# A change to a kernel

A Trainium2 kernel in Tile. Each change is traced through the code before it is run; then its result is given, and at the end why.

## The inputs

From the reference program:

~~~python
D_MODEL = 1024
BATCH = 1
SEQ = 1024
DEPTH = 2
HEAD_DIM = 64
D_MIX = D_MODEL
N_Q_HEADS = 8
N_KV_HEADS = 2
GQA_GROUP = N_Q_HEADS // N_KV_HEADS
ATTN_W = N_Q_HEADS * HEAD_DIM
KV_W = N_KV_HEADS * HEAD_DIM
N_SG_HEADS = 4
SG_W = N_SG_HEADS * HEAD_DIM
SG_CHUNK = 128
N_CONV_GROUPS = 4
CONV_W = N_CONV_GROUPS * HEAD_DIM
CONV_K = 3
D_FF = 2816
Q_BLOCK = 128
GRID_W = 64
ROPE_THETA = 10000.0
AXIS_DIM = HEAD_DIM // 2
EPS = 1e-6
PROJ_SPLITS = (ATTN_W, KV_W, KV_W, SG_W, SG_W, CONV_W, CONV_W, CONV_W)
PROJ_W = sum(PROJ_SPLITS)
kernel_name = "hybrid_parallel_heads_encoder"
_drawn_inputs = setup_inputs
def setup_inputs(seed: int = 0) -> dict:
    key = jax.random.key(seed)
    ks = jax.random.split(key, 16)
    f32 = jnp.float32
    nrm = lambda k, shape, s: jax.random.normal(k, shape, f32) * s
    res_scale = (2.0 * DEPTH) ** -0.5
    return {
        "x": jax.random.normal(ks[0], (BATCH, SEQ, D_MODEL), f32),
        "norm1_g": 1.0 + nrm(ks[1], (DEPTH, D_MODEL), 0.02),
        "w_in": nrm(ks[2], (DEPTH, D_MODEL, PROJ_W), D_MODEL ** -0.5),
        "q_norm_g": 1.0 + nrm(ks[3], (DEPTH, HEAD_DIM), 0.02),
        "k_norm_g": 1.0 + nrm(ks[4], (DEPTH, HEAD_DIM), 0.02),
        "sg_norm_g": 1.0 + nrm(ks[5], (DEPTH, SG_W), 0.02),
        "sg_w": nrm(ks[6], (DEPTH, N_SG_HEADS, SG_CHUNK, SG_CHUNK), 0.5 * SG_CHUNK ** -0.5),
        "sg_b": 1.0 + nrm(ks[7], (DEPTH, N_SG_HEADS, SG_CHUNK), 0.1),
        "conv_w": nrm(ks[8], (DEPTH, CONV_K, CONV_W), CONV_K ** -0.5),
        "w_out": nrm(ks[9], (DEPTH, D_MIX, D_MODEL), D_MIX ** -0.5 * res_scale),
        "norm2_g": 1.0 + nrm(ks[10], (DEPTH, D_MODEL), 0.02),
        "ffn_w_up": nrm(ks[11], (DEPTH, D_MODEL, 2 * D_FF), D_MODEL ** -0.5),
        "ffn_conv_w": nrm(ks[12], (DEPTH, CONV_K, 2 * D_FF), CONV_K ** -0.5),
        "ffn_w_down": nrm(ks[13], (DEPTH, D_FF, D_MODEL), D_FF ** -0.5 * res_scale),
    }
def setup_inputs(seed=0):
    import zlib
    import numpy as np
    out = dict(_drawn_inputs(seed))
    spreads = {}
    factors = {'norm1_g': 3.778,
     'q_norm_g': 32.478,
     'k_norm_g': 34.12,
     'sg_norm_g': 40.319,
     'norm2_g': 18.286,
     'sg_b': 4.008}
    for name, (base, spread) in spreads.items():
        noise = np.random.default_rng([zlib.crc32(name.encode()), seed]).standard_normal(out[name].shape)
        drawn = base * np.exp(spread * noise) if base else spread * noise
        out[name] = __import__('jax').numpy.asarray(drawn.astype(out[name].dtype))
    for name, factor in factors.items():
        out[name] = (out[name] * factor).astype(out[name].dtype)
    return out
~~~

## The kernel

This version passes the check below. Parts that the changes do not touch are left out, as marked.

~~~python
from contextlib import ExitStack
import concourse.bass as bass
import concourse.tile as tile
from concourse import mybir
from concourse._compat import with_exitstack
from concourse.masks import make_identity
F32 = mybir.dt.float32
F32R = mybir.dt.float32r
AF = mybir.ActivationFunctionType
ALU = mybir.AluOpType
AX = mybir.AxisListType
P = 128
D = 1024
NT = 1024
NB = NT // P
KC = D // P
DFF = 2816
NFF = DFF // P
EPS = 1e-6
C_K, C_SU, C_CB, C_CC, C_CX = 512, 768, 1280, 1536, 1792
FILL = (4.0, 1.5, 3.0)
TAIL = 1
LAG = 2
SLOTS = (0, 1, 3, 4)
QSLOT = 5
CHUNKS = (3, 4, 4)
DW = (
    ("E3", "E4", "E8", "W3", "E1", "E2"), ("H4", "H2"),
    ("E3", "E4", "E8", "W3", "E1", "E2", "E0", "E6"),
)
DA = ("H5", "H3")
DRING = (
    "W1", "W4", "Z0", "Z1", "G0", "G2", "G3", "W2", "W5", "G4", "G1", "G5", "E5", "E7", "E9",
    "G6", "G7", "W0",
)
D_LO = "vvp"
FREE = (0, 6)
D_LO0 = "pvpvpvpvpvpv"
D_T = "p"
D_SUM = "vvvv"
UPRING = ("E0", "E1", "E2", "E6", "E7", "E9", "G6", "G7", "E5")
GK = "W0"
assert 2 * sum(CHUNKS) == NFF
WO_RAW = ("E5", "G1", "G0", "W1")
WO_H = "aaaa"
WO_L = "vpvp"
PRE = 16.0
CW0 = ("E8", "E1", "W0")
KVLEAD = 1
SGB = 3
QT0 = KVLEAD + 7
CWE = ("p", "p")
MANUAL = {mybir.EngineType.DVE, mybir.EngineType.Pool, mybir.EngineType.Activation}
class Trunk:
    def __init__(self, ctx, tc, ins, out):
        self.tc, self.nc, self.out = tc, tc.nc, out
        self.i = ins
        nc = self.nc
        self.sb = ctx.enter_context(tc.tile_pool(name="sb", bufs=1))
        self.sm = ctx.enter_context(tc.tile_pool(name="sm", bufs=1))
        self.ps = ctx.enter_context(
            tc.tile_pool(name="ps", bufs=2, space=bass.MemoryType.PSUM)
        )
        self.n = 0
        self.ident = self.sm.tile([P, P], F32, tag="ident", name="ident")
        make_identity(nc, self.ident)
        self.identr = self.sm.tile([P, P], F32R, tag="identr", name="identr")
        nc.vector.tensor_copy(self.identr, self.ident)
        self.mhalf = self.sm.tile([P, 8], F32, tag="mhalf", name="mhalf")
        nc.gpsimd.memset(self.mhalf, -0.5)
        self.accn = 0
        self.splitn = 0
    def name(self, s):
        self.n += 1
        return f"{s}_{self.n}"
    def slot(self, tag, shape, dt=F32):
        return self.sb.tile([P] + list(shape), dt, tag=tag, name=self.name(tag))
    def S(self, tag, shape=(1024,), dt=F32):
        return self.slot(tag, shape, dt)
    def small(self, tag, shape, dt=F32, bufs=2):
        return self.sm.tile(list(shape), dt, tag=tag, bufs=bufs, name=self.name(tag))
    def big(self, dt=F32):
        return self.ps.tile([P, 1024], dt, tag="big", bufs=2, name=self.name("big"))
    def acc(self, kind=None, dt=F32):
        if kind is None:
            kind = ("pa", "po", "pa", "pf")[self.accn % 4]
            self.accn += 1
        return self.ps.tile(
            [P, 512], dt, tag=kind, bufs=2 if kind == "pa" else 1, name=self.name(kind)
        )
    def copy(self, eng, out, in_):
        nc = self.nc
        if eng == "a":
            nc.scalar.activation(out, in_, AF.Copy)
        elif eng == "v":
            nc.vector.tensor_copy(out, in_)
        else:
            nc.gpsimd.tensor_scalar(
                out=out, in0=in_, scalar1=1.0, scalar2=1.0, op0=ALU.mult, op1=ALU.mult
            )
    def split(self, h, l, src, eh, el):
        self.copy(eh, h, src)
        e = self.nc.vector if el == "v" else self.nc.gpsimd
        e.tensor_tensor(out=l, in0=src, in1=h.bitcast(F32), op=ALU.subtract)
    def rstd(self, ss, n, width=1, tag=""):
        ms = self.small("ms" + tag, [P, width], bufs=2)
        self.nc.gpsimd.tensor_scalar(
            out=ms, in0=ss, scalar1=1.0 / n, scalar2=EPS, op0=ALU.mult, op1=ALU.add
        )
        r = self.small("rs" + tag, [P, width], bufs=3)
        self.nc.gpsimd.tensor_tensor(out=r, in0=ms, in1=self.mhalf[:, 0:width], op=ALU.pow)
        return r
    def mm3(self, out, lh, ll, rh, rl, start, stop):
        mm = self.nc.tensor.matmul
        mm(out, lh, rh, start=start, stop=False)
        mm(out, lh, rl, start=False, stop=False)
        mm(out, ll, rh, start=False, stop=stop)
    def wpiece(self, src, raw, h, l, eh="p", el="p"):
        sh = list(src.shape[1:])
        w = self.S(raw, sh)
        self.nc.sync.dma_start(w, src)
        th, tl = self.S(h, sh, F32R), self.S(l, sh, F32R)
        self.split(th, tl, w, eh, el)
        return th, tl
    def consts(self, L):
        nc, i = self.nc, self.i
        raw = self.S("W4", [2, P])
        nc.gpsimd.memset(raw, 0.0)
        fw = i["ffn_conv_w"][L]
        for k in range(2):
            nc.sync.dma_start(
                raw[44 * k : 44 * k + 44, 0, :], fw[k].rearrange("(m c) -> m c", c=P)
            )
        nc.sync.dma_start(raw[0:44, 1, :], fw[2].rearrange("(m c) -> m c", c=P))
        nc.sync.dma_start(
            raw[88:94, 0, :], i["conv_w"][L].rearrange("k (j c) -> (k j) c", c=P)
        )
        nc.sync.dma_start(raw[94:98, 0, :], i["sg_b"][L])
        pt = self.acc()
        for j in range(2):
            nc.tensor.transpose(pt[:, j * P : (j + 1) * P], raw[:, j, :], self.ident)
# ... lines 142 to 148 left out
        gs = self.small("gs", [P, 384], bufs=1)
        nc.sync.dma_start(gs[:, 0:64], i["q_norm_g"][L].partition_broadcast(P))
        nc.sync.dma_start(gs[:, 64:128], i["k_norm_g"][L].partition_broadcast(P))
        nc.sync.dma_start(gs[:, 128:384], i["sg_norm_g"][L].partition_broadcast(P))
        self.gs = gs
    def fcw(self, m, k):
        if m >= NFF:
            return self.csth[:, k, m - NFF : m - NFF + 1]
        o = (0, 44, 128)[k] + m
        return self.cst[:, o : o + 1]
    def ropetabs(self):
        nc = self.nc
        cs = self.S("W4", [2, 8, 64])
        nc.sync.dma_start(cs[:, 0], self.i["cos_tab"].rearrange("(b p) c -> p b c", p=P))
        nc.sync.dma_start(cs[:, 1], self.i["sin_tab"].rearrange("(b p) c -> p b c", p=P))
        res = []
        for n, tag in ((0, "Z0"), (1, "Z1")):
# ... lines 166 to 175 left out
            gv = g.rearrange("p (x s f) -> p x s f", x=2, s=2)
            tv = t[:, 1].rearrange("p b (x s f) -> p b x s f", x=2, s=2)
            sv = cs[:, 1].rearrange("p b (x s f) -> p b x s f", x=2, s=2)
            for x in range(2):
                for s in range(2):
                    nc.vector.tensor_tensor(
                        out=tv[:, :, x, s, :],
                        in0=sv[:, :, x, s, :],
                        in1=gv[:, x, 1 - s, :].unsqueeze(1).to_broadcast([P, 8, 16]),
# ... lines 185 to 188 left out
    def load_g(self, g, tag):
        t = self.slot(tag, [D])
        self.nc.sync.dma_start(t, g.partition_broadcast(P))
        return t
    def alloc_hT(self):
        tags = [p[hl] for hl in range(2) for p in self.hreg]
        return [self.slot(t, [KC, 512], F32R) for t in tags]
    def norm_a(self, b, xt, g, tags):
        nc = self.nc
        xs = self.S(tags[b % 2])
        ss = self.small("ss", [P, 1], bufs=4)
        nc.scalar.activation(xs, xt, AF.Square, accum_out=ss)
        r = self.rstd(ss, D, tag="x")
        nc.vector.scalar_tensor_tensor(
            out=xs, in0=xt, scalar=r, in1=g, op0=ALU.mult, op1=ALU.mult
        )
        return xs
    def norm_b(self, b, xs, hT):
# ... lines 207 to 212 left out
        h, l = hT[b // 4], hT[2 + b // 4]
        s = slice((b % 4) * P, (b % 4 + 1) * P)
        pv = pt.rearrange("p (k t) -> p k t", k=KC)
        self.nc.scalar.activation(h[:, :, s], pv, AF.Copy)
        nc.vector.tensor_tensor(
            out=l[:, :, s], in0=pv, in1=h[:, :, s].bitcast(F32), op=ALU.subtract
        )
    def hblk(self, hT, b, k):
        s = slice((b % 4) * P, (b % 4 + 1) * P)
        return hT[b // 4][:, k, s], hT[2 + b // 4][:, k, s]
    def tok_mm(self, acc, hT, b, W, kper):
        for k in range(KC):
            lh, ll = self.hblk(hT, b, k)
            wh, wl = W[k // kper]
            self.mm3(acc, lh, ll, wh[:, k % kper, :], wl[:, k % kper, :], k == 0, k == KC - 1)
    def chan_mm_steps(self, acc, hT, half, W):
        wh, wl = W
        mm = self.nc.tensor.matmul
        for k in range(KC):
            h, l = hT[half][:, k, :], hT[2 + half][:, k, :]
            for j, (a, b) in enumerate(((wh, h), (wh, l), (wl, h))):
                mm(acc, a[:, k, :], b, start=k + j == 0, stop=k == KC - 1 and j == 2)
                if k < KC - 1 or j < 2:
                    yield
    def chan_mm(self, acc, hT, half, W):
        wh, wl = W
        for k in range(KC):
            self.mm3(
                acc, wh[:, k, :], wl[:, k, :], hT[half][:, k, :], hT[2 + half][:, k, :],
                k == 0, k == KC - 1,
            )
    def w_cols(self, L, c0, n):
        return self.i["w_in"][L][:, c0 : c0 + n].rearrange("(k p) c -> p k c", p=P)
    def load_wsv(self, L, js=range(4)):
        v = self.w_cols(L, C_SU, 512)
        raws = ("E8", "E9", "G6", "W0") if L == 0 else ("E8", "E9", "E8", "E9")
        for j in js:
            self.wsv[j] = self.wpiece(
                v[:, 2 * j : 2 * j + 2, :], raws[j], f"E{j}", f"E{4 + j}",
                *(("a", "v") if L == 0 and j % 2 == 0 else ("p", "p")),
            )
    def susv(self, L, b, hT):
# ... lines 255 to 271 left out
    def load_sgw(self, L):
        nc = self.nc
        ws = self.S("W4", [4, P])
        nc.sync.dma_start(ws, self.i["sg_w"][L].rearrange("h p q -> p h q"))
        pt = self.acc()
        for h in range(4):
            nc.tensor.transpose(pt[:, h * P : (h + 1) * P], ws[:, h, :], self.ident)
        t = self.S("W2", [2, 4, P], F32R)
        pv = pt.rearrange("p (h q) -> p h q", h=4)
        nc.scalar.activation(t[:, 0], pv, AF.Copy)
        nc.vector.tensor_tensor(out=t[:, 1], in0=pv, in1=t[:, 0].bitcast(F32), op=ALU.subtract)
        self.wst = t
    def sg_half(self, half):
        nc = self.nc
        for h in range(4):
            acc = self.acc()
            av = acc[:, 0:256].rearrange("p (n c) -> p n c", c=64)
            cs = slice(h * 64, h * 64 + 64)
            self.mm3(
                av, self.wst[:, 0, h, :], self.wst[:, 1, h, :],
# ... lines 292 to 298 left out
        B = self.S(("E2", "W2")[half], [2, 512])
# ... lines 300 to 308 left out
    def conv3(self, t, u, w):
        nc = self.nc
        nc.scalar.activation(t, u, AF.Copy, scale=w[1])
        nc.vector.scalar_tensor_tensor(
            out=t[:, 1:NT], in0=u[:, 0 : NT - 1], scalar=w[0], in1=t[:, 1:NT],
            op0=ALU.mult, op1=ALU.add,
        )
        nc.vector.scalar_tensor_tensor(
            out=t[:, 0 : NT - 1], in0=u[:, 1:NT], scalar=w[2], in1=t[:, 0 : NT - 1],
            op0=ALU.mult, op1=ALU.add,
        )
    def cw_load(self, L, c0, n):
        return self.wpiece(
            self.w_cols(L, c0, P), "E5" if n else CW0[0], ("G6", "G7")[n % 2] if n else CW0[1],
            ("W0", "W3")[n % 2] if n else CW0[2], *(CWE if n == 0 else ("p", "p")),
        )
    def conv_steps(self, L, hT):
        nc = self.nc
        order = [(j, c) for j in range(2) for c in (C_CC, C_CX, C_CB)]
        self.mC = [None, None]
        W = {0: self.cw_load(L, order[0][1], 0)}
        for n, (j, c) in enumerate(order):
# ... lines 331 to 337 left out
            for half in range(2):
                s = slice(half * 512, half * 512 + 512)
                pm = self.acc("pf")
                yield from self.chan_mm_steps(pm, hT, half, W[n])
                if c == C_CC:
                    nc.scalar.activation(cc[:, s], pm, AF.Copy)
                elif c == C_CX:
                    nc.vector.tensor_tensor(out=cc[:, s], in0=pm, in1=cc[:, s], op=ALU.mult)
                    if half == 1:
                        w = [self.cst[:, 88 + 2 * k + j : 89 + 2 * k + j] for k in range(3)]
                        self.conv3(t, cc, w)
                else:
                    nc.vector.tensor_tensor(out=t[:, s], in0=pm, in1=t[:, s], op=ALU.mult)
                yield
    def load_kvw(self, L):
        v = self.w_cols(L, C_K, 256)
        self.kvw = [
            self.wpiece(v[:, 4 * j : 4 * j + 4, :], ("E8", "E9")[j], ("G6", "G7")[j],
                        ("W0", "W3")[j], "a", "v")
            for j in range(2)
        ]
    def load_qw(self, L):
        v = self.w_cols(L, 0, 512)
        h, l = (self.slot(t, [KC, 512], F32R) for t in self.xreg)
        for j in range(4):
            raw = self.S(("E8", "E9")[j % 2], [2, 512])
            self.nc.sync.dma_start(raw, v[:, 2 * j : 2 * j + 2, :])
            s = slice(2 * j, 2 * j + 2)
            self.split(h[:, s], l[:, s], raw, "pa"[j % 2], "pv"[j % 2])
        self.qw = [(h, l)]
    def rope(self, dst, acc, nh, tab, b, tmp):
        nc = self.nc
        w = nh * 64
        a3 = acc[:, 0:w].rearrange("p (h c) -> p h c", c=64)
        t1 = tmp[:, 0, 0:w].rearrange("p (h c) -> p h c", c=64)
        t2 = tmp[:, 1, 0:w].rearrange("p (h c) -> p h c", c=64)
        nc.scalar.activation(t2, a3, AF.Square)
        ss = self.small("ssq", [P, 8], bufs=2)
        nc.vector.tensor_reduce(out=ss[:, 0:nh], in_=t2, op=ALU.add, axis=AX.X)
        r = self.rstd(ss[:, 0:nh], 64, nh)
        C = tab[:, 0, b, :].unsqueeze(1).to_broadcast([P, nh, 64])
        nc.vector.tensor_tensor(out=t1, in0=a3, in1=C, op=ALU.mult)
        a5 = acc[:, 0:w].rearrange("p (g s f) -> p g s f", s=2, f=16)
        t5 = tmp[:, 1, 0:w].rearrange("p (g s f) -> p g s f", s=2, f=16)
        S = tab[:, 1, b, :].rearrange("p (x s f) -> p x s f", s=2, f=16)
        for s in range(2):
# ... lines 384 to 393 left out
    def kv_block(self, b, hT):
        nc = self.nc
        if b % 4 == 0:
            for g in range(2):
                self.kT[g][b // 4] = self.S(("E9", "W1", "W4", "W5")[2 * g + b // 4], [2, 512], F32R)
            self.V[b // 4] = self.S(("E3", "E4")[b // 4], [4, 2, 2, 64], F32R)
        acc = self.acc("pa")
        self.tok_mm(acc[:, 0:256], hT, b, self.kvw, 4)
        av = acc[:, 128:256].rearrange("p (g c) -> p g c", c=64)
        V = self.V[b // 4]
        nc.scalar.activation(V[:, b % 4, :, 0, :], av, AF.Copy)
        nc.vector.tensor_tensor(
            out=V[:, b % 4, :, 1, :], in0=av, in1=V[:, b % 4, :, 0, :].bitcast(F32),
            op=ALU.subtract,
        )
        kr = self.small("kr", [P, 128], bufs=2)
        if b == 0:
            self.ktmp = self.S("E5", [4, 2, 128])
        tmp = self.ktmp[:, b % 4]
        self.rope(kr, acc, 2, self.ktab, b, tmp)
        if b == 0:
            self.kcat = self.S("E0", [2, 2, 2, 2, 64], F32R)
        kc = self.kcat[:, b % 2]
        k3 = kr.rearrange("p (g c) -> p g c", c=64)
# ... lines 418 to 428 left out
    def q_block(self, b, hT):
        if b % 2 == 0:
            self.q[b // 2] = self.S(f"G{2 + b // 2}", [2, 512])
        acc = self.big()[:, 0:512]
        self.tok_mm(acc, hT, b, self.qw, 8)
        tmp = self.S(f"E{6 + b % 2}", [2, 512])
        self.rope(self.q[b // 2][:, b % 2, :], acc, 8, self.qtab, b, tmp)
    def q_transpose(self, b):
        nc = self.nc
# ... lines 438 to 445 left out
        for e in range(2):
# ... lines 447 to 449 left out
            nc.vector.tensor_tensor(
                out=qT[64:128, :, e, :], in0=src, in1=h.bitcast(F32), op=ALU.subtract
            )
        self.qT = qT.rearrange("p j e t -> p (j e) t")
    def ring(self):
        self.phn += 1
        return f"E{6 + self.phn % 3}"
    def att_scores(self, u, r, pu):
        nc = self.nc
        g = u % 2
        S = self.big()
# ... lines 461 to 475 left out
    def att_T(self, kc, pu):
# ... lines 477 to 484 left out
        nc.vector.tensor_tensor(
            out=hl[:, 1, :], in0=pt, in1=hl[:, 0, :].bitcast(F32), op=ALU.subtract
        )
        return hl
    def att_PV(self, u, kc, O, hl):
        v = self.V[kc // 4][:, kc % 4, u % 2].rearrange("p l c -> p (l c)")
        self.nc.tensor.matmul(O, v, hl[:, 0, :], start=kc == 0, stop=False)
        self.nc.tensor.matmul(O, v, hl[:, 1, :], start=False, stop=kc == 7)
    def att_out(self, u, O):
# ... lines 494 to 496 left out
        if b % 4 == 0:
            self.mA[th][g] = self.S((("E0", "E1"), ("G2", "G3"))[th][g], [2, 512])
        Ov = O.rearrange("p (j e t) -> p j e t", j=2, e=2)
        tmp = self.small("ot", [P, 2, P], bufs=2)
        s = slice((b % 4) * P, (b % 4 + 1) * P)
        A = self.mA[th][g]
        nc.scalar.activation(tmp[0:64], Ov[64:128, :, 0, :], AF.Copy)
        nc.scalar.activation(tmp[64:128], Ov[0:64, :, 1, :], AF.Copy)
        nc.vector.tensor_tensor(out=A[0:64, :, s], in0=Ov[0:64, :, 0, :], in1=tmp[0:64], op=ALU.add)
        nc.vector.tensor_tensor(
            out=A[64:128, :, s], in0=Ov[64:128, :, 1, :], in1=tmp[64:128], op=ALU.add
        )
    def attention(self, filler):
        NU = 2 * NB
        due = PRE
        prev = None
        left = []
        for u in range(NU + 2):
            if u < NU:
                pu = self.slot(self.xreg[u % 2], [4, 1024])
            O, hls = None, []
            for kc in range(8):
                if u == 0:
                    while due >= 1:
                        next(filler, None)
                        due -= 1
                if 0 < u <= NU:
                    hls.append(self.att_T(kc, prev))
                if u < NU and kc in SLOTS:
                    self.att_scores(u, SLOTS.index(kc), pu)
                if u % 2 == 1 and u < NU - 1 and kc == QSLOT:
                    self.q_transpose(u // 2 + 1)
                if u <= NU:
                    due += FILL[0] if u == 0 else FILL[2] if u == NU else FILL[1]
                while due >= 1:
                    next(filler, None)
                    due -= 1
                if left:
                    self.att_PV(*left.pop(0))
                    if not left:
                        self.att_out(u - 2, O0)
                if 0 < u <= NU and kc >= LAG:
                    O = O or self.acc("po")
                    self.att_PV(u - 1, kc - LAG, O, hls[kc - LAG])
            if 0 < u <= NU:
# ... lines 542 to 544 left out
                O0 = O
                if not left:
                    self.att_out(u - 1, O)
            prev = pu
    def load_wo0(self, L):
        v = self.i["w_out"][L][:, 0:512].rearrange("(k p) c -> p k c", p=P)
        T = [self.slot(t, [2, 4, 512], F32R) for t in self.xreg]
        raws = []
        for j in range(4):
            raw = self.S(WO_RAW[j], [2, 512])
            k = (4, 6, 0, 2)[j]
            self.nc.sync.dma_start(raw, v[:, k : k + 2, :])
            raws.append(raw)
        for j in range(4):
            t, s = T[j // 2], slice(2 * (j % 2), 2 * (j % 2) + 2)
            self.split(t[:, 0, s, :], t[:, 1, s, :], raws[j], WO_H[j], WO_L[j])
        self.wo0 = [(t[:, 0], t[:, 1]) for t in (T[1], T[0])]
    def load_wo1(self, L):
        v = self.i["w_out"][L][:, 512:1024].rearrange("(k p) c -> p k c", p=P)
        raws = []
        for j in range(4):
            raw = self.S(("E5", "E8", "E3", "E4")[j], [2, 512])
            self.nc.sync.dma_start(raw, v[:, 2 * j : 2 * j + 2, :])
            raws.append(raw)
        self.wo1 = []
        for j in range(4):
            th = self.S(("E9", "W1", "W4", "W5")[j], [2, 512], F32R)
            tl = self.S(("G4", "G0", "E6", "E7")[j], [2, 512], F32R)
            self.split(th, tl, raws[j], "pa"[j % 2], "pv"[j % 2])
            self.wo1.append((th, tl))
    def out_proj(self, b, half):
        nc = self.nc
        th = b // 4
        s = slice((b % 4) * P, (b % 4 + 1) * P)
        t = slice(b * P, (b + 1) * P)
        n = b % 2
        mh = self.S(("G6", "G7")[n], [8, P], F32R)
        ml = self.S(("W0", "W3")[n], [8, P], F32R)
        srcs = [
            (slice(4, 6), self.mB[th][:, :, s]), (6, self.mC[0][:, t]), (7, self.mC[1][:, t]),
            (slice(0, 2), self.mA[th][0][:, :, s]), (slice(2, 4), self.mA[th][1][:, :, s]),
        ]
        for k, src in srcs:
            self.split(mh[:, k, :], ml[:, k, :], src, "a", "p")
        acc = self.acc()
        W, kper = (self.wo0, 4) if half == 0 else (self.wo1, 2)
        for n, k in enumerate([4, 5, 6, 7, 0, 1, 2, 3]):
            wh, wl = W[k // kper]
# ... lines 593 to 597 left out
    def norm2_alloc(self):
        self.raw = [self.slot(t, [KC, 512]) for t in self.hreg[0]]
        self.A = {n: self.slot(t, [2, 4, 512], F32R) for n, t in zip(("11", "12"), self.xreg)}
    def norm2_b(self, b, xs):
# ... lines 602 to 607 left out
        pv = pt.rearrange("p (k t) -> p k t", k=KC)
        s = slice((b % 4) * P, (b % 4 + 1) * P)
        r0, r1 = self.raw
        if b == 4:
            self.A["22"] = self.slot(self.xo[0], [2, 4, 512], F32R)
        if b < 4:
            nc.scalar.activation(r0[:, :, s], pv, AF.Copy)
        for n, k in (("11", 0), ("12", 4)) if b < 4 else (("22", 4),):
            h, l = self.A[n][:, 0, :, s], self.A[n][:, 1, :, s]
            self.split(h, l, pv[:, k : k + 4, :], "a", "v")
        if b >= 4:
            a11, a12, s3, s2 = r0[:, 0:4, s], r0[:, 4:8, s], r1[:, 0:4, s], r1[:, 4:8, s]
            nc.vector.tensor_tensor(out=s3, in0=a11, in1=pv[:, 0:4, :], op=ALU.subtract)
            nc.vector.tensor_tensor(out=s2, in0=pv[:, 4:8, :], in1=s3, op=ALU.subtract)
            nc.gpsimd.tensor_tensor(out=a11, in0=s2, in1=a11, op=ALU.add)
            nc.gpsimd.tensor_tensor(out=a12, in0=a12, in1=s2, op=ALU.subtract)
    def norm2_end(self, names):
        r0, r1 = self.raw
# ... lines 626 to 630 left out
        ):
            if n not in names:
                continue
            if isinstance(where, str):
                t = self.A[n] = self.slot(where, [2, 4, 512], F32R)
                for k in (0, 2):
                    self.split(t[:, 0, k : k + 2], t[:, 1, k : k + 2], src[:, k : k + 2], "a", els[k // 2])
            else:
                t = self.A[n] = [self.S(w, [2, 512], F32R) for w in where]
                for k in range(2):
                    self.split(t[k], t[2 + k], src[:, 2 * k : 2 * k + 2], "a", els[k])
    def norm2_step(self, b, xs, g, xout):
        self.out_proj(b, 1)
        self.nc.sync.dma_start(xout[b], self.x[b])
        if b >= 1:
            xs[b - 1] = self.norm_a(b - 1, self.x[b - 1], g, ("G1", "G5"))
        if b >= 2:
            self.norm2_b(b - 2, xs[b - 2])
    def a_op(self, n, k):
        t = self.A[n]
        if isinstance(t, list):
            return t[k // 2][:, k % 2, :], t[2 + k // 2][:, k % 2, :]
        return t[:, 0, k, :], t[:, 1, k, :]
    def up_load(self, L, f, which=(0, 1)):
        raws = []
        for j in which:
            m = f + j * NFF
            v = self.i["ffn_w_up"][L][:, m * P : (m + 1) * P].rearrange("(k p) c -> p k c", p=P)
            w = self.S(("E3", "E4", "E8", "W3")[(2 * f + j) % 4], [KC, P])
            self.nc.sync.dma_start(w, v)
            raws += [w[:, 0:4], w[:, 4:8]]
        return raws
    def up_split(self, src, el="p"):
        t = self.S(UPRING[self.wun % len(UPRING)], [2, 4, P], F32R)
        self.wun += 1
        self.split(t[:, 0], t[:, 1], src, "a", el)
        return t
    def up_prep(self, f, raws, steps=("11", "T1", "T2", "21", "T3", "22", "T4")):
        b11, b21, b12, b22 = raws
        B = self.B.setdefault(f, {})
        of = {"11": b11, "T1": b11, "T2": b11, "21": b21, "T3": b12, "22": b22, "T4": b21}
        subs = {"T1": (b12, b11), "T2": (b22, b11), "T3": (b22, b12), "T4": (b21, b11)}
        for n in steps:
            t = n.upper()
            if t in subs and t not in self.formed.setdefault(f, set()):
                p, q = subs[t]
                self.formed[f].add(t)
                self.nc.gpsimd.tensor_tensor(out=of[t], in0=p, in1=q, op=ALU.subtract)
            if n == t:
                early = f < 2 and n in ("11", "21")
                B[n] = self.up_split(of[n], "v" if early or n in ("11", "T2", "T3") else "p")
    def block_mm(self, out, a, B, first, last):
        mm = self.nc.tensor.matmul
        for k in range(4):
            h, l = self.a_op(a, k)
            wh, wl = B[:, 0, k, :], B[:, 1, k, :]
            for j, (w, x) in enumerate(((wh, h), (wh, l), (wl, h))):
                mm(
                    out, w, x, start=first and k + j == 0, stop=k == 3 and j == 2,
                    skip_group_check=True,
                )
    def up_ahead(self, f, B):
        u, c2 = self.acc("pa"), self.acc(("po", "pf")[f])
        self.block_mm(u, "11", B["11"], True, False)
        self.block_mm(c2, "12", B["21"], True, True)
        return u, c2
    def up_ahead_copy(self, f, u, c2):
        if f == 0:
            self.p1 = self.S(GK)
        p1 = self.p1[:, f * 512 : f * 512 + 512]
        self.nc.scalar.activation(p1, u, AF.Copy)
        return u, c2, p1
    def up_tile(self, f, B, ahead=None, L=None):
        nc = self.nc
        if f < 2:
            self.tmp[f] = self.slot(self.hreg[0][1 - f], [4, 1024])
        tmp = self.tmp[f % 2]
        ug, uv, tg, tv = (tmp[:, n, :] for n in range(4))
        lo, hi = slice(0, 512), slice(512, 1024)
        p1, p5, u1 = tg[:, lo], tg[:, hi], tv[:, lo]
        add = lambda out, ps, sb: nc.vector.tensor_tensor(out=out, in0=ps, in1=sb, op=ALU.add)
        cp = lambda out, ps: nc.scalar.activation(out, ps, AF.Copy)
        if ahead:
            u, c2, p1 = ahead
            c5 = self.big()[:, lo] if f == 0 else self.acc("po")
        else:
            u, c2, c5 = (self.acc(t) for t in ("pa", "po", "pf"))
            self.block_mm(u, "11", B["11"], True, False)
            cp(p1, u)
        if not ahead:
            self.block_mm(c5, "S1", B["T1"], True, False)
            cp(p5, c5)
        self.block_mm(u, "S2", B["T2"], False, False)
        cp(u1, u)
        if ahead:
            self.block_mm(c5, "S1", B["T1"], True, False)
            cp(p5, c5)
        if not ahead:
            self.block_mm(c2, "12", B["21"], True, True)
        add(ug[:, lo], c2, p1)
        self.block_mm(u, "S3", B["T3"], False, False)
        add(uv[:, hi], u, p5)
        scales = lambda j: [self.fcw(j, k) for k in range(3)]
        if L is not None:
            self.order = ExitStack()
            self.order.enter_context(self.tc.manual_schedule(engines=MANUAL))
            self.down_begin(L)
        self.block_mm(c5, "S4", B["22"], False, True)
        add(uv[:, lo], c5, u1)
        self.block_mm(u, "22", B["T4"], False, True)
        if L is None:
            cp(ug[:, hi], u)
        cg, cv = self.big(), self.big()
        self.conv3(cv, uv, scales(NFF + f))
        if L is not None:
            self.down_ops(0, 1, (0,))
            cp(ug[:, hi], u)
        self.conv3(cg, ug, scales(f))
        if L is not None:
            self.down_ops(0, 1, (1,))
            nc.scalar.activation(uv, cv, AF.Copy)
            cv = uv
            self.down_ops(0, 1, (2,))
        nc.scalar.activation(ug, cg, AF.Tanh, scale=0.5)
        nc.vector.scalar_tensor_tensor(
            out=tg, in0=ug, scalar=1.0, in1=cg, op0=ALU.add, op1=ALU.mult
        )
        if f % 2 == 0:
            self.gk = tv if f == 0 else self.S(GK)
            nc.vector.tensor_tensor(out=self.gk, in0=cv, in1=tg, op=ALU.mult)
            nc.sync.dma_start(self.gdram[f // 2][:, 0, :], self.gk[:, lo])
            return
        nc.vector.tensor_tensor(out=tv, in0=cv, in1=tg, op=ALU.mult)
        a11, a21, a12, a22 = self.gk[:, lo], self.gk[:, hi], tv[:, lo], tv[:, hi]
        s1, s2, s3, s4 = (tmp[:, n // 2, (n % 2) * 512 : (n % 2) * 512 + 512] for n in range(4))
        for e, o, p, q, op in (
            (0, s3, a11, a21, ALU.subtract), (1, s1, a21, a22, ALU.add),
            (2, s2, s1, a11, ALU.subtract), (3, s4, a12, s2, ALU.subtract),
        ):
            self.vp("p" if L is not None else D_SUM[e]).tensor_tensor(out=o, in0=p, in1=q, op=op)
        g = self.gdram[f // 2]
        for q, row in (((1, 6), tv), ((2, 3), tmp[:, 0, :]), ((5, 4), tmp[:, 1, :])):
            row = row.rearrange("p (a c) -> p a c", a=2)
            if q[0] > q[1]:
                for n in range(2):
                    nc.sync.dma_start(g[:, q[n], :], row[:, n])
            else:
                nc.sync.dma_start(g[:, q[0] : q[1] + 1 : q[1] - q[0], :], row)
    def vp(self, e):
        return self.nc.vector if e == "v" else self.nc.gpsimd
    def down_w(self, L, c):
        W = []
        for tag in DW[c]:
            if tag[0] == "H":
                t = self.slot(tag, [4, D])
                W += [t[:, n, :] for n in range(4)]
            else:
                W.append(self.S(tag))
        for n, w in enumerate(W):
            f = 2 * sum(CHUNKS[:c]) + n
            self.nc.sync.dma_start(w, self.i["ffn_w_down"][L][f * P : (f + 1) * P, :])
        lo, hi = slice(0, 512), slice(512, 1024)
        self.dW[c] = [
            (W[2 * n][:, lo], W[2 * n][:, hi], W[2 * n + 1][:, lo], W[2 * n + 1][:, hi])
            for n in range(len(W) // 2)
        ]
    def down_split(self, src):
        t = self.S(DRING[self.drn % len(DRING)], [2, 512], F32R)
        e = D_LO0[self.drn] if self.drn < len(D_LO0) else D_LO[self.drn % len(D_LO)]
        self.drn += 1
        self.split(t[:, 0], t[:, 1], src, "a", e)
        return t
    def down_ops(self, c, m, pairs=None):
        sub = lambda o, p, q: self.vp(D_T).tensor_tensor(out=o, in0=p, in1=q, op=ALU.subtract)
        ops, i0 = self.dops.setdefault((c, m), []), sum(CHUNKS[:c])
        G = self.dG.setdefault(c, {})
        for n in pairs or range(CHUNKS[c]):
            b11, b12, b21, b22 = self.dW[c][n]
            if m % 2 == 0:
                w = min(2, 7 - m)
                G[n] = self.ga[self.dan // 4 % 2][:, self.dan % 4]
                self.dan += 1
                self.nc.sync.dma_start(G[n][:, 0:w], self.gdram[i0 + n][:, m : m + w, :])
            if m == 2:
                sub(b11, b12, b11)
            elif m == 3:
                sub(b11, b22, b11)
            elif m == 5:
                sub(b12, b22, b12)
            elif m == 6:
                sub(b21, b21, b11)
            a = self.down_split(G[n][:, m % 2])
            ops.append((a, self.down_split((b11, b21, b11, b11, b22, b12, b21)[m])))
    def down_begin(self, L):
        self.drn = self.dan = 0
        self.ga = [self.slot(t, [4, 2, 512]) for t in DA]
        self.dops = {}
        self.down_ops(0, 0)
        self.alloc_x(self.xreg)
        xout = self.out[0].rearrange("(b p) d -> b p d", p=P)
        for b in range(NB):
            self.load_x(b, xout)
    def down_step(self, c, m, store):
        nc = self.nc
        x0, x1 = self.xt
        lo, hi = slice(0, 512), slice(512, 1024)
        x11, x12, x21, x22 = x0[:, :, lo], x0[:, :, hi], x1[:, :, lo], x1[:, :, hi]
        d = (x11, x11, x22, x12, x12, x22, x21)[m]
        if m == 0:
            self.dU = [self.acc(k) for k in ("pa", "po", "pa", "pf")]
        elif m == 2:
            self.dV = [self.big() for _ in range(2)]
        ops = self.dops.pop((c, m))
        for h in range(2):
            if m in (0, 3, 5, 6):
                banks = self.dU[2 * h : 2 * h + 2]
                parts = [(banks[j], 2 * h + j) for j in range(2)]
            else:
                bg = self.big() if m == 1 else self.dV[h]
                banks = [bg[:, lo], bg[:, hi]]
                parts = [(bg.rearrange("p (j c) -> p j c", j=2), slice(2 * h, 2 * h + 2))]
            order = [(n, j) for j in range(2) for n in range(len(ops))]
            if c == 0 and m < 2:
                order.sort()
            for n, j in order:
                o, s = banks[j], slice((2 * h + j) * P, (2 * h + j + 1) * P)
                a, b = ops[n]
                ah, al = a[:, 0, s], a[:, 1, s]
                for q, (p, r) in enumerate(((ah, b[:, 0]), (ah, b[:, 1]), (al, b[:, 0]))):
                    nc.tensor.matmul(
                        o, p, r, start=n + q == 0 and m < 3,
                        stop=n == len(ops) - 1 and q == 2, skip_group_check=True,
                    )
            for src, b in parts:
                nc.vector.tensor_tensor(out=d[:, b], in0=src, in1=d[:, b], op=ALU.add)
            if c + 1 == len(CHUNKS) and store is not None and m in (4, 6):
                for b in (2 * h, 2 * h + 1):
                    b += 2 * (m - 4)
                    nc.sync.dma_start(store[b], self.x[b])
    def down(self, L, store):
        steps = [(c, m) for c in range(len(CHUNKS)) for m in range(7)]
        for n, (c, m) in enumerate(steps):
            if n + 1 < len(steps) and steps[n + 1] not in self.dops:
                self.down_ops(*steps[n + 1])
            if m == 2 and c + 1 < len(CHUNKS):
                self.down_w(L, c + 1)
            self.down_step(c, m, store)
            if (c, m) == FREE:
                self.order.close()
    def alloc_x(self, tags):
        t = [self.slot(tag, [4, D]) for tag in tags]
        self.xt = t
        self.x = [t[b // 4][:, b % 4, :] for b in range(NB)]
    def load_x(self, b, src):
        self.nc.sync.dma_start(self.x[b], src[b])
    def run(self, depth):
        nc, i = self.nc, self.i
        xin = i["x"][0].rearrange("(b p) d -> b p d", p=P)
        xout = self.out[0].rearrange("(b p) d -> b p d", p=P)
        gdram = self.tc.dram_tile([NFF // 2, P, 7, 512], F32, name="gdram")
        self.gdram = [gdram[n] for n in range(NFF // 2)]
        self.xreg, self.hreg = ("H0", "H1"), [("H2", "H3"), ("H4", "H5")]
        for L in range(depth):
            if L == 0:
                self.alloc_x(self.xreg)
            hT = self.alloc_hT()
            self.su, self.vnh, self.vnl = [0, 0], [0, 0], [0, 0]
            self.mB, self.mA = [0, 0], [[0, 0], [0, 0]]
            self.kT, self.V, self.q = [[0, 0], [0, 0]], [0, 0], [0] * 4
            self.phn = self.wun = 0
            self.wsv = [None] * 4
            if L > 0:
                g1 = self.load_g(i["norm1_g"][L], "W1")
                self.load_wsv(L)
                self.consts(L)
            xs = [None] * NB
            for b in range(NB + 2):
                if b < NB:
                    if L == 0:
                        self.load_x(b, xin)
                        if b == 0:
                            g1 = self.load_g(i["norm1_g"][L], "W1")
                            self.load_wsv(L, (0, 1))
                        elif b == 1:
                            self.load_wsv(L, (2, 3))
                            self.consts(L)
                    xs[b] = self.norm_a(b, self.x[b], g1, ("Z0", "Z1"))
                if 0 <= b - 1 < NB:
                    self.norm_b(b - 1, xs[b - 1], hT)
                if 0 <= b - 2 < NB:
                    self.susv(L, b - 2, hT)
            self.load_kvw(L)
            self.load_sgw(L)
            self.load_qw(L)
            self.ropetabs()
            if L > 0:
                for b in range(NB):
                    nc.sync.dma_start(xout[b], self.x[b])
            self.sg_half(0)
            for n in range(NB + KVLEAD):
                if n < NB:
                    self.kv_block(n, hT)
                if n == SGB:
                    self.sg_half(1)
                if n >= KVLEAD:
                    self.q_block(n - KVLEAD, hT)
                if n == QT0:
                    self.q_transpose(0)
            filler = self.conv_steps(L, hT)
            with self.tc.manual_schedule(engines={mybir.EngineType.PE}):
                self.attention(filler)
                for _ in filler:
                    pass
            self.load_wo0(L)
            self.xo = self.hreg[1]
            self.alloc_x(self.xo)
            for b in range(NB):
                self.load_x(b, xin if L == 0 else xout)
            self.load_wo1(L)
            for b in range(NB):
                self.out_proj(b, 0)
            g2 = self.load_g(i["norm2_g"][L], "E5")
            self.norm2_alloc()
            ahead, raws, self.tmp = [], {}, [None, None]
            self.B, self.formed = {}, {}
            for b in range(NB):
                self.norm2_step(b, xs, g2, xout)
                if b == 2:
                    raws[0], raws[1] = self.up_load(L, 0), self.up_load(L, 1, (0,))
                elif b == 4:
                    self.up_prep(0, raws[0], ("11", "21", "T1", "t2", "t3", "t4"))
            raws[1] += self.up_load(L, 1, (1,))
            with self.tc.manual_schedule(engines=MANUAL):
                xs[7] = self.norm_a(7, self.x[7], g2, ("G1", "G5"))
                ahead.append(self.up_ahead(0, self.B[0]))
                self.up_prep(1, raws[1], ("11", "21"))
                self.norm2_b(6, xs[6])
                ahead[0] = self.up_ahead_copy(0, *ahead[0])
                self.up_prep(0, raws[0], ("T2",))
                self.norm2_b(7, xs[7])
                self.up_prep(0, raws[0], ("T3",))
                ahead.append(self.up_ahead(1, self.B[1]))
                ahead[1] = self.up_ahead_copy(1, *ahead[1])
                self.norm2_end(("S2", "S1", "S3"))
                self.up_prep(0, raws[0], ("22",))
# ... lines 976 to 980 left out
            for f in range(NFF):
                if f > 0 and f + 1 < NFF:
                    raws[f + 1] = self.up_load(L, f + 1)
                    self.up_prep(f + 1, raws.pop(f + 1))
                if f + 1 == NFF:
                    self.dW, self.dG = {}, {}
                    self.down_w(L, 0)
                self.up_tile(
                    f, self.B.pop(f), ahead[f] if f < 2 else None, L if f + 1 == NFF else None
                )
            self.down(L, xout if L == depth - 1 else None)
@with_exitstack
def trunk(ctx: ExitStack, tc: tile.TileContext, ins, out, depth):
    Trunk(ctx, tc, ins, out).run(depth)
_INS = [
# ... lines 996 to 998 left out
_OUTS = [((1, 1024, 1024), "float32")]
def _rope_tables():
    import numpy as np
    f = np.float32
    inv = (f(1.0) / np.power(f(10000.0), np.arange(16, dtype=f) * f(2) / f(32))).astype(f)
    t = np.arange(NT)
    cos, sin = [], []
    for pos in (t // 64, t % 64):
        a = (pos.astype(f)[:, None] * inv[None, :]).astype(np.float64)
        c, s = np.cos(a).astype(f), np.sin(a).astype(f)
        cos += [c, c]
        sin += [-s, s]
    return np.concatenate(cos, 1), np.concatenate(sin, 1)
def kernel(**inputs):
# ... lines 1013 to 1021 left out
    for name, a in data.items():
        arrays[f"in_{name}_dram"] = a
        aps[name] = nc.dram_tensor(
            f"in_{name}_dram", a.shape, _mybir.dt.from_np(a.dtype), kind="ExternalInput"
        ).ap()
    out = nc.dram_tensor(
# ... lines 1028 to 1034 left out
~~~

## The check

Each version is built for the chip and then run in the instruction-level simulator with its race detector on. The run must end, and the outputs must be finite and agree with the reference within bounds. A version can fail by a data race, a semaphore race, a deadlock, NaN or inf, wrong values, a read of memory that it has not written, or a refusal by the build. The simulator fills memory that was never written with NaN and refuses most reads of bytes that still belong to an earlier tile. Tile gives a tile its slot at its first write; tiles of one tag take their slots in the order in which the code first writes them, while other ready work may be reordered; a deadlock over slots is found when the kernel is built. The race detector takes semaphore waits and drains, with what follows from them, as order. Queue order serves between TensorE's matmuls and transposes, except in the row-tile case below; on another engine it does not order a compute instruction's write after an earlier compute instruction's read, whatever the distance. It also counts as data races, when nothing orders them, two engines on one PSUM bank and 32-partition quadrant, reads included; two matmuls from different row tiles of one tiling mode into one bank and quadrant; and two Pool instructions in which different Q7 cores both read or both write the same 16 partitions, the cores being counted from each operand's start partition. A wait on an engine's compute instruction covers its earlier compute instructions. Most reads of SBUF or PSUM bytes last written under another tensor's name are refused, padding included.

## Change 1, to the kernel above

~~~diff
--- before.py
+++ after.py
@@ -38,6 +38,8 @@
 D_LO0 = "pvpvpvpvpvpv"
 D_T = "p"
 D_SUM = "vvvv"
+D_SUM0 = "pppp"
+LATE = (0, 2)
 UPRING = ("E0", "E1", "E2", "E6", "E7", "E9", "G6", "G7", "E5")
 GK = "W0"
 assert 2 * sum(CHUNKS) == NFF
@@ -761,13 +763,22 @@
             nc.sync.dma_start(self.gdram[f // 2][:, 0, :], self.gk[:, lo])
             return
         nc.vector.tensor_tensor(out=tv, in0=cv, in1=tg, op=ALU.mult)
+        if L is None:
+            self.up_sums(f, tmp, D_SUM)
+        else:
+            self.down_ops(0, 2)
+            self.last_sums = lambda: self.up_sums(f, tmp, D_SUM0)
+    def up_sums(self, f, tmp, engines):
+        nc = self.nc
+        lo, hi = slice(0, 512), slice(512, 1024)
+        tv = tmp[:, 3, :]
         a11, a21, a12, a22 = self.gk[:, lo], self.gk[:, hi], tv[:, lo], tv[:, hi]
         s1, s2, s3, s4 = (tmp[:, n // 2, (n % 2) * 512 : (n % 2) * 512 + 512] for n in range(4))
         for e, o, p, q, op in (
             (0, s3, a11, a21, ALU.subtract), (1, s1, a21, a22, ALU.add),
             (2, s2, s1, a11, ALU.subtract), (3, s4, a12, s2, ALU.subtract),
         ):
-            self.vp("p" if L is not None else D_SUM[e]).tensor_tensor(out=o, in0=p, in1=q, op=op)
+            self.vp(engines[e]).tensor_tensor(out=o, in0=p, in1=q, op=op)
         g = self.gdram[f // 2]
         for q, row in (((1, 6), tv), ((2, 3), tmp[:, 0, :]), ((5, 4), tmp[:, 1, :])):
             row = row.rearrange("p (a c) -> p a c", a=2)
@@ -800,18 +811,18 @@
         self.drn += 1
         self.split(t[:, 0], t[:, 1], src, "a", e)
         return t
+    def down_load(self, c, m):
+        i0, w = sum(CHUNKS[:c]), min(2, 7 - m)
+        for n in range(CHUNKS[c]):
+            g = self.dG[c, n, m // 2] = self.ga[self.dan // 4 % 2][:, self.dan % 4]
+            self.dan += 1
+            self.nc.sync.dma_start(g[:, 0:w], self.gdram[i0 + n][:, m : m + w, :])
     def down_ops(self, c, m, pairs=None):
         sub = lambda o, p, q: self.vp(D_T).tensor_tensor(out=o, in0=p, in1=q, op=ALU.subtract)
-        ops, i0 = self.dops.setdefault((c, m), []), sum(CHUNKS[:c])
-        G = self.dG.setdefault(c, {})
+        ops = self.dops.setdefault((c, m), [])
         for n in pairs or range(CHUNKS[c]):
             b11, b12, b21, b22 = self.dW[c][n]
-            if m % 2 == 0:
-                w = min(2, 7 - m)
-                G[n] = self.ga[self.dan // 4 % 2][:, self.dan % 4]
-                self.dan += 1
-                self.nc.sync.dma_start(G[n][:, 0:w], self.gdram[i0 + n][:, m : m + w, :])
-            if m == 2:
+            if m == 2 and c > 0:
                 sub(b11, b12, b11)
             elif m == 3:
                 sub(b11, b22, b11)
@@ -819,13 +830,17 @@
                 sub(b12, b22, b12)
             elif m == 6:
                 sub(b21, b21, b11)
-            a = self.down_split(G[n][:, m % 2])
+            a = self.down_split(self.dG[c, n, m // 2][:, m % 2])
             ops.append((a, self.down_split((b11, b21, b11, b11, b22, b12, b21)[m])))
     def down_begin(self, L):
         self.drn = self.dan = 0
         self.ga = [self.slot(t, [4, 2, 512]) for t in DA]
         self.dops = {}
+        self.down_load(0, 0)
+        self.down_load(0, 2)
         self.down_ops(0, 0)
+        for b11, b12, _, _ in self.dW[0]:
+            self.vp(D_T).tensor_tensor(out=b11, in0=b12, in1=b11, op=ALU.subtract)
         self.alloc_x(self.xreg)
         xout = self.out[0].rearrange("(b p) d -> b p d", p=P)
         for b in range(NB):
@@ -871,7 +886,11 @@
         steps = [(c, m) for c in range(len(CHUNKS)) for m in range(7)]
         for n, (c, m) in enumerate(steps):
             if n + 1 < len(steps) and steps[n + 1] not in self.dops:
+                if steps[n + 1][1] % 2 == 0:
+                    self.down_load(*steps[n + 1])
                 self.down_ops(*steps[n + 1])
+            if (c, m) == LATE:
+                self.last_sums()
             if m == 2 and c + 1 < len(CHUNKS):
                 self.down_w(L, c + 1)
             self.down_step(c, m, store)
~~~

### Trace

1. The diff, hunk by hunk.
- Constants: `D_SUM0 = "pppp"` and `LATE = (0, 2)` are new.
- `up_tile` tail: for L None the sums go through `up_sums(f, tmp, D_SUM)`. For the last tile, `self.down_ops(0, 2)` is issued and the sums become the closure `last_sums`. Touches tmp, `self.gk` (tag `GK = "W0"`), gdram rows, and the DRING tags taken by `down_ops`.
- `up_sums`: same four tensor_tensors and the same DMAs, engine chosen by string.
- `down_load`: the gdram loads split out, with `self.dan` and `self.ga` (tags H5, H3).
- `down_ops`: no load, and the m == 2 subtraction only for c > 0.
- `down_begin`: loads for m 0 and 2, then b11 = b12 - b11 for the three pairs of chunk 0.
- `down`: calls `down_load` for even m, and `last_sums()` at step (0, 2).

2. When is the last tile? NFF = 2816 // 128 = 22, so L is passed at f = 21, which is odd. CHUNKS sum to 11 pairs, and `f // 2` = 10. Pair 10 belongs to chunk 2 (pairs 7..10). The first load of its rows is `down_load(2, 0)`, issued while step (1, 6) is handled, long after (0, 2). The rows written by `up_sums` therefore precede their readers in code order, and DRAM row data is in place by dependency. That use of the delay is sound.

3. Staging slots: does `down_load(0, 2)` overwrite anything live? `dan` runs 0, 1, 2 for m = 0, giving ga[0][0..2]. For m = 2 it runs 3, 4, 5, giving ga[0][3], ga[1][0], ga[1][1]. These are distinct. The load for m = 4 takes dan 6, 7, 8, that is ga[1][2], ga[1][3], ga[0][0]. The last replaces the m = 0 data, which m = 0 and m = 1 splits have already read. Width `w` is 2 for m = 0, 2, 4 and 1 for m = 6. The key `(c, n, m // 2)` gives 0 for m 0 and 1, 1 for m 2 and 3, so `down_ops(0, 3)` finds its entry although no load is issued for odd m. Closed by the key.

4. Is the early subtraction of b11 right? `down_ops(0, 0)` takes b11 raw, and its splits are issued before the new loop. `down_ops(0, 1)` takes b21, untouched. `down_ops(0, 2)` then takes b11, which holds b12 - b11, exactly what the skipped m == 2 line made. At m = 3, `sub(b11, b22, b11)` follows the same value as before. The operands are fp32 SBUF on Pool, legal. Values hold.

5. tmp lifetime. `self.tmp[f] = self.slot(self.hreg[0][1 - f], [4, 1024])` with hreg[0] = ("H2", "H3") gives tmp[1] tag H2. Tag H2 is next taken by `down_w(L, 1)` through `DW[1]` = ("H4", "H2"), at m == 2 of c = 0. In `down`, `if (c, m) == LATE: self.last_sums()` stands just above that branch, so every read of tmp comes earlier in code than the new H2 tile's first write. With these two lines in this order, H2 is safe.

6. gk lifetime, the other input. `self.gk = tv if f == 0 else self.S(GK)` at f = 20 makes a tile on tag W0, pool `sb` with bufs=1. `up_sums` reads `self.gk[:, lo]` and `self.gk[:, hi]`. Question: does something take W0 between the end of f = 21 and (0, 2)? DRING is the place to look: W1 0, W4 1, Z0 2, Z1 3, G0 4, G2 5, G3 6, W2 7, W5 8, G4 9, G1 10, G5 11, E5 12, E7 13, E9 14, G6 15, G7 16, W0 17. It has 18 entries, W0 last.

7. Count of `down_split` calls. `down_begin` sets drn = 0. `down_ops(0, 0)`: `CHUNKS[0]` = 3 pairs, two splits each, drn 0..5. The three calls `down_ops(0, 1, (0,))`, `(1,)`, `(2,)` use drn 6..11. The newly placed `self.down_ops(0, 2)` uses drn 12..17: pair 0 takes E5 and E7, pair 1 E9 and G6, pair 2 G7 and then W0. So the b split of pair 2 allocates a new W0 tile, before the sums that still read the old W0 tile. In the passing code the sums are issued inside `up_tile`, and drn 17 only in `down`, so the old tile was finished first.

8. Does this only reorder harmlessly? The new tile's first write is `self.copy("a", h, src)` on Activation. With one slot, that write has to await the release of gk, and the release depends on all accessors of gk, the three sums that read it included: s3 = a11 - a21, s1 = a21 + a22, s2 = s1 - a11. They are all on Pool because of `D_SUM0 = "pppp"`.

9. Can Pool run the sums first? The engine of the low half at drn 17: `len(D_LO0)` is 12, so `D_LO[17 % 3]` = D_LO[2] = "p". The low-half subtraction of the W0 split is a Pool instruction reading `h.bitcast(F32)`, the output of the stalled Activation copy. It is written before the sums. The schedule is `manual_schedule(engines=MANUAL)` with DVE, Pool and Activation, entered in `up_tile` before `down_begin`, and closed only after step `FREE = (0, 6)`. Pool therefore keeps written order there: the low half, later the work of `down_ops(0, 3)`, then the sums.

10. The cycle: Activation copy into W0 needs gk released; release needs the Pool sums; the sums stand behind the Pool low half; the low half needs the Activation copy. No instruction in the ring can go first. Had Pool been free to reorder, the sums could have been hoisted, as their inputs gk and tv are ready; the manual order forbids it.

11. Remaining places, briefly. `down` skips (0, 2) since it is already in `self.dops`, so no second load or split occurs. `up_sums` for earlier f keeps DVE, as `D_SUM` has v four times. The Pool order s3, s1, s2, s4 on fp32 in SBUF is legal for the engine; partitions are the same in each operand, so each core rereads its own 16.

12. Weighing. The loads, subtraction values and H2 hold up. The W0 slot is demanded by split 17 while gk still has readers that follow on the same ordered Pool stream. That is certain under the fixed order, and slot cycles are found at build, ahead of any value or race check. The expected outcome is a deadlock over tag W0.

Verdict before the run: it deadlocks (chance of passing: 4 in 100).

### Result

The version deadlocked.

~~~text
DeadlockException: Deadlock detected!
Tile H2_1347_8193 (needed by I-8198, InstDMACopy from kernel.py::802) is waiting for a slot of tag 'H2' of pool 'sb' (bufs=1); all of that tag's slots are held by H2_1021_5159.
Tile E4_1407_8688 (needed by I-8696, InstDMACopy from kernel.py::802) is waiting for a slot of tag 'E4' of pool 'sb' (bufs=1); all of that tag's slots are held by E4_1302_7885.
Tile E3_1406_8687 (needed by I-8695, InstDMACopy from kernel.py::802) is waiting for a slot of tag 'E3' of pool 'sb' (bufs=1); all of that tag's slots are held by E3_1301_7884.
Tile W3_1409_8690 (needed by I-8698, InstDMACopy from kernel.py::802) is waiting for a slot of tag 'W3' of pool 'sb' (bufs=1); all of that tag's slots are held by W3_1304_7887.
Tile E8_1408_8689 (needed by I-8697, InstDMACopy from kernel.py::802) is waiting for a slot of tag 'E8' of pool 'sb' (bufs=1); all of that tag's slots are held by E8_1303_7886.
Tile E1_1410_8691 (needed by I-8699, InstDMACopy from kernel.py::802) is waiting for a slot of tag 'E1' of pool 'sb' (bufs=1); all of that tag's slots are held by E1_1305_7888.
Tile E2_1411_8692 (needed by I-8700, InstDMACopy from kernel.py::802) is waiting for a slot of tag 'E2' of pool 'sb' (bufs=1); all of that tag's slots are held by E2_1306_7889.
Tile W0_1333_8076 (needed by I-8077, InstActivation from kernel.py::96) is waiting for a slot of tag 'W0' of pool 'sb' (bufs=1); all of that tag's slots are held by W0_1300_7881.
If the tiles on a line above must be live at the same time, raise bufs= for their tag or give some of them another tag.
  line 1049, in kernel: with _tile.TileContext(nc, schedule_with_timeline_sim=True) as tc:
~~~

## Trying a fix

Steps 7 to 10 found it: W0_1333_8076, needed by the Activation copy I-8077, is split 17's tile, and W0_1300_7881 is gk. The delayed sums need gk outside the DRING tags; E6 is absent from DRING, DW[0] and DW[1].

~~~diff
--- before.py
+++ after.py
@@ -759,5 +759,5 @@
         )
         if f % 2 == 0:
-            self.gk = tv if f == 0 else self.S(GK)
+            self.gk = tv if f == 0 else self.S("E6" if f + 2 == NFF else GK)
             nc.vector.tensor_tensor(out=self.gk, in0=cv, in1=tg, op=ALU.mult)
             nc.sync.dma_start(self.gdram[f // 2][:, 0, :], self.gk[:, lo])
~~~

Split 17 now follows only an older gk on W0, and E6 is next taken by DW[2] at step (1, 2). The new risk is the wait before gk: with seven splits per tile, E6 holds tile 21's first operand, B["11"]. Its matmuls do not read gk and precede the manual region, so no cycle forms. H2 should free once the sums run. A second fault among the early loads remains possible, but the staging slots are distinct. Chance of passing: 84 in 100.

The patched version passed the check.

The build finished and every check passed. The patch cures the fault for the check and keeps the delayed sums and the early `down_ops(0, 2)`. It adds one wait: gk of tile 20 now waits for tile 21's `B["11"]` matmuls to release E6. That holder is counted partly through left-out lines, as a guess at tile 0's "T4" split and tile 1's remaining five. The patched version was not run on a chip.

## Why change 1 failed

Tile gives a one-slot tag to its next tile only after every access to the old tile, so no access to the old tile may stand, in the fixed order of an engine, behind the new tile's first write or behind an instruction that depends on that write. Here the sums stood on Pool behind split 17's low half, which reads what the Activation copy writes. Before the change the sums were issued in `up_tile`, before split 17. The other tile lines follow from this cycle: H2's holder waits for the same sums, and the E and W3 lines likely wait behind it. The rule comes from how Tile allocates slots, and the message bears it out.

On a chip. The build stops while the instructions are being ordered, so no program exists and nothing reaches a chip.

The trace in hindsight. Steps 7 to 10 hold and decided it. Step 5's question about H2 is settled as well: H2 stands in the message because its readers, the delayed sums, never run, and the code order it described is right. The values in step 4 and the staging slots in step 3 were not tested by the first run, which ended at build; the patched version keeps those lines and passed.

To carry over. When readers of a one-slot tile are delayed past new allocations from a tag ring, count the ring to see whether its next entries include that tile's tag, and whether the engine order holds the readers behind the new write or behind an instruction that depends on it, on any engine.
